# A change to a kernel

A Trainium2 kernel in Tile. Each change is traced through the code before it is run; then its result is given, and at the end why.

## The inputs

From the reference program:

~~~python
D_MODEL = 2048
BATCH = 1
SEQ = 256
DEPTH = 1
SSM_WIDTH = D_MODEL // 2
SSM_GROUP = 16
SSM_GROUPS = SSM_WIDTH // SSM_GROUP
SSM_STATE = 64
ATTN_WIDTH = D_MODEL - SSM_WIDTH
HEAD_DIM = 128
N_HEADS = ATTN_WIDTH // HEAD_DIM
DILATED_BRANCHES = ((128, 1), (512, 4), (2048, 16))
FFN_HIDDEN = ((8 * D_MODEL + 3 * 256 - 1) // (3 * 256)) * 256
IN_PROJ_WIDTH = SSM_WIDTH + 3 * ATTN_WIDTH
N_MOD = 6
DT_MIN = 1e-3
DT_MAX = 1e-1
NORM_EPS = 1e-6
MASK_VALUE = -1e30
DEPTH_2 = 2
GRID_W = 64
CTX_LEN = 256
ROPE_THETA = 10000.0
Q_BLOCK = 128
LN_EPS = 1e-6
RMS_EPS = 1e-6
A_HEADS = 8
A_Q_LORA = 768
A_KV_LORA = 512
A_NOPE = 128
A_ROPE = 64
A_V = 128
A_SCALE = (A_NOPE + A_ROPE) ** -0.5
B_HEADS = 8
B_KV_HEADS = 2
B_GROUP = B_HEADS // B_KV_HEADS
B_HEAD_DIM = 128
B_SCALE = B_HEAD_DIM ** -0.5
A_WIDTH = A_HEADS * A_V
B_WIDTH = B_HEADS * B_HEAD_DIM
ATTN_WIDTH_2 = A_WIDTH + B_WIDTH
C_EXPAND = 2
C_WIDTH = C_EXPAND * D_MODEL
C_GROUPS = 16
N_EVEN = (DEPTH_2 + 1) // 2
def setup_inputs(seed=0):
    out = dict(first_inputs(seed))
    for name, value in second_inputs(seed + 1).items():
        if name != "x":
            out[name + "_2"] = value
    return out
def setup_inputs(seed=0):
    import zlib
    import numpy as np
    out = dict(_drawn_inputs(seed))
    spreads = {}
    factors = {'norm1_w': 8.0,
     'ssm_a_re': 64.0,
     'ssm_a_im': 64.0,
     'ssm_log_dt': 64.0,
     'ssm_b_re': 64.0,
     'ssm_b_im': 64.0,
     'ssm_c_re': 64.0,
     'ssm_c_im': 64.0,
     'q_norm_w': 8.0,
     'k_norm_w': 8.0,
     'norm2_w': 8.0,
     'ctx_2': 8.0,
     'c_ctx_2': 5.682,
     'ada_b_2': 8.0,
     'ln_b_2': 4.135,
     'w_in_attn_2': 3.416,
     'wq_b_2': 8.0,
     'q_lora_norm_2': 8.0,
     'kv_lora_norm_2': 8.0,
     'wkv_b_2': 5.081,
     'q_norm_b_2': 24.734,
     'k_norm_b_2': 26.119,
     'w_out_attn_2': 3.517}
    for name, (base, spread) in spreads.items():
        noise = np.random.default_rng([zlib.crc32(name.encode()), seed]).standard_normal(out[name].shape)
        drawn = base * np.exp(spread * noise) if base else spread * noise
        out[name] = __import__('jax').numpy.asarray(drawn.astype(out[name].dtype))
    for name, factor in factors.items():
        out[name] = (out[name] * factor).astype(out[name].dtype)
    return out
~~~

## The kernel

This version passes the check below. Parts that the changes do not touch are left out, as marked.

~~~python
from contextlib import ExitStack
import concourse.bass as bass
import concourse.tile as tile
from concourse import mybir
from concourse._compat import with_exitstack
F32 = mybir.dt.float32
F32R = mybir.dt.float32r
I32 = mybir.dt.int32
AF = mybir.ActivationFunctionType
ALU = mybir.AluOpType
AX = mybir.AxisListType
PSUM = bass.MemoryType.PSUM
# ... lines 13 to 16 left out
ALPHA = 2.0 ** 0.5
# ... lines 18 to 30 left out
class Lane:
# ... lines 32 to 58 left out
    def finish(self):
        while not self.done:
            self._next()
@with_exitstack
def kernel_body(ctx: ExitStack, tc: tile.TileContext, A, out, stop=None, dump=None):
    nc = tc.nc
    V, S, G, PE, SY = nc.vector, nc.scalar, nc.gpsimd, nc.tensor, nc.sync
    const = ctx.enter_context(tc.tile_pool(name="const", bufs=1))
    wp = ctx.enter_context(tc.tile_pool(name="wp", bufs=1))
    sl = ctx.enter_context(tc.tile_pool(name="sl", bufs=1))
    wk = ctx.enter_context(tc.tile_pool(name="wk", bufs=1))
# ... lines 70 to 74 left out
    def uname(s):
        count[0] += 1
        return f"{s}_{count[0]}"
    def slab(shape, dt=F32):
        return sl.tile(shape, dt, name=uname("sl"), tag="sl", bufs=NSLAB)
    BUFS = {"wa": 3, "wb": 2, "wc": 2, "wd": 2}
    def w2(shape, tag="wa"):
        return (s2 if tag == "wd" else wk).tile(shape, F32, name=uname(tag), tag=tag, bufs=BUFS[tag])
    def small(shape, tag, dt=F32, bufs=3):
        return wk.tile(shape, dt, name=uname(tag), tag="st_" + tag + "_".join(map(str, shape)), bufs=bufs)
    def junk_tile():
        return wk.tile([128, 512], F32, name=uname("jk"), tag="jk", bufs=1)
    def ps_mm():
        return pp.tile([128, 512], F32, name=uname("mm"), tag="mm", bufs=4)
    def ps_tp():
        return pp.tile([128, 512], F32, name=uname("tp"), tag="tp", bufs=2)
    def ps_at():
        return pp.tile([128, 512], F32, name=uname("at"), tag="at", bufs=2)
    ident = const.tile([128, 128], F32)
# ... lines 94 to 96 left out
    def mm(o, l, r, start, stop):
        PE.matmul(o, l, r, start=start, stop=stop)
# ... lines 99 to 109 left out
    S.activation(out=condT[:, 0:16], in_=pc0[:, 0:16], func=AF.Silu)
# ... lines 111 to 115 left out
        V.tensor_scalar(out=w, in0=src, scalar1=float(scale), scalar2=EPS, op0=ALU.mult, op1=ALU.add)
        V.tensor_scalar(out=yi, in0=w.bitcast(I32), scalar1=1, scalar2=None, op0=ALU.logical_shift_right)
        V.tensor_scalar(out=yi, in0=yi, scalar1=-1, scalar2=0x5F3759DF, op0=ALU.mult, op1=ALU.add)
        V.tensor_scalar(out=w, in0=w, scalar1=-0.5, scalar2=None, op0=ALU.mult)
# ... lines 120 to 130 left out
    def split(src, hi, lo):
        S.copy(hi, src)
        V.tensor_sub(lo, src, hi.bitcast(F32))
    def transposes(src, n, nt, evac):
        cpb = 512 // (nt * 128)
        for c0 in range(0, n, cpb):
            m = min(cpb, n - c0)
            b = ps_tp()
            for c in range(m):
                for t in range(nt):
                    o = (c * nt + t) * 128
                    PE.transpose(b[:, o:o + 128], src(c0 + c, t), ident)
            evac(b[:, 0:m * nt * 128].rearrange("p (c n) -> p c n", c=m), c0, m)
    lanes = {}
# ... lines 145 to 149 left out
        raw = wp.tile([128, 2, 512], F32, name=uname("raw"), tag="raw", bufs=NRAW)
# ... lines 151 to 154 left out
        raw = wp.tile([128, 2, 512], F32, name=uname(tag), tag=tag, bufs=3)
# ... lines 156 to 158 left out
        raw = wp.tile([128, 2, 512], F32, name=uname("raw"), tag="raw", bufs=NRAW)
# ... lines 160 to 163 left out
        wh = wp.tile([128, 2, 512], F32R, name=uname("wh"), tag="wh", bufs=3)
# ... lines 165 to 168 left out
        ps = [ps_mm() for _ in range(2)]
# ... lines 170 to 178 left out
    def gemm(parts, W, r0, nk, c0, n, korder=None, stagger=0):
        ps = [ps_mm() for _ in parts]
        cols = c0 if isinstance(c0, list) else [(c0, n)]
        ks = korder or list(range(nk))
        held = []
# ... lines 184 to 198 left out
        return wp.tile([128, 1024], F32, name=uname("acc"), tag="acc", bufs=2)
    def ada_add(acc, raw, vec, kk, first=False):
# ... lines 201 to 226 left out
            raw = wp.tile([128, 2, 512], F32, name=uname("raw"), tag="raw", bufs=NRAW)
# ... lines 228 to 233 left out
    def to_cols(dsts, half, add, mul=None):
# ... lines 235 to 251 left out
    def ada_pe(W, bc, i, chunks, dst, add, mul=None):
# ... lines 253 to 276 left out
    g1, g2, gl, gf = [], [], [], []
# ... lines 278 to 282 left out
        def cols(dsts, add, mul=None):
# ... lines 284 to 296 left out
        for dsts, i, add in (((shl, shc), 0, 0.0), ((scl, scc), 1, 1.0)):
# ... lines 298 to 320 left out
    def modulate(act, xn, s_col, sh_col, ns, k0):
        cur = {}
        def evac(b, c0, m):
            if c0 == 0:
                cur["f"] = slab([128, 4, 256])
# ... lines 326 to 332 left out
    sp = b1.enter_context(tc.tile_pool(name="sp", bufs=1))
# ... lines 334 to 336 left out
    def load_x(src, t, h):
        xt = slab([128, 1024])
        SY.dma_start(xt, src[0, t * 128:(t + 1) * 128, h * 1024:(h + 1) * 1024])
        return xt
    uT = []
    def ssm():
        pool32 = []
        for _ in range(2):
            big = slab([32, 8, 128])
            pool32 += [big[:, i] for i in range(8)]
        s32 = pool32.pop
        are, aim = s32(), s32()
        SY.dma_start(are, A["ssm_a_re"][0].rearrange("(gg g2) n -> gg (g2 n)", g2=2))
        SY.dma_start(aim, A["ssm_a_im"][0].rearrange("(gg g2) n -> gg (g2 n)", g2=2))
        dtl = sp.tile([32, 2], F32, name=uname("dt"))
        SY.dma_start(dtl, A["ssm_log_dt"].rearrange("o (gg g2) -> (o gg) g2", g2=2))
        dt = sp.tile([32, 2], F32, name=uname("dt"))
        S.activation(out=dt, in_=dtl, func=AF.Exp)
# ... lines 355 to 366 left out
        for g in range(2):
            c = slice(64 * g, 64 * g + 64)
            V.tensor_scalar(out=mag[:, c], in0=are[:, c], scalar1=dt[:, g:g + 1], scalar2=None, op0=ALU.mult)
            V.tensor_scalar(out=ang[:, c], in0=aim[:, c], scalar1=dt[:, g:g + 1], scalar2=None, op0=ALU.mult)
        S.activation(out=mag, in_=mag, func=AF.Exp)
        trig = []
        BIG = 12582912.0
        for quarter in (0.25, 0.0):
            k = ts(ang, 1.0 / TWO_PI, ALU.mult, quarter, ALU.add)
            ts(k, BIG, ALU.add, o=k)
            ts(k, BIG, ALU.subtract, o=k)
# ... lines 378 to 385 left out
            trig.append(tt(r, mag, ALU.mult, o=r))
# ... lines 387 to 390 left out
        tt(den, t0, ALU.add, o=den)
        V.reciprocal(out=den, in_=den)
        nr = ts(abr, -1.0, ALU.add)
        zr = tt(nr, are, ALU.mult)
        tt(abi, aim, ALU.mult, o=t0)
        tt(zr, t0, ALU.add, o=zr)
        tt(zr, den, ALU.mult, o=zr)
        tt(nr, aim, ALU.mult, o=t0)
        zi = tt(abi, are, ALU.mult, o=nr)
        tt(zi, t0, ALU.subtract, o=zi)
        tt(zi, den, ALU.mult, o=zi)
        yield 1.5
        sm = sp.tile([128, 4, 32], F32, name="ssm_cols")
        b = ps_tp()
        for i, s in enumerate((abr, abi, zr, zi)):
            PE.transpose(b[:, i * 32:(i + 1) * 32], s, ident[0:32, 0:32])
# ... lines 407 to 410 left out
        def square(sr, si, dr, di):
            V.tensor_tensor(out=tmp[:, 0], in0=sr, in1=sr, op=ALU.mult)
            V.tensor_tensor(out=tmp[:, 1], in0=si, in1=si, op=ALU.mult)
            V.tensor_tensor(out=dr, in0=tmp[:, 0], in1=tmp[:, 1], op=ALU.subtract)
# ... lines 415 to 417 left out
        V.tensor_scalar(out=co[:, 1, 0], in0=co[:, 0, 1], scalar1=-1.0, scalar2=None, op0=ALU.mult)
# ... lines 419 to 421 left out
        def products(half):
            gs = slice(16 * half, 16 * half + 16)
            prt = [slab([128, 4, 256]) for _ in range(2)]
            pr = [prt[j // 4][:, j % 4] for j in range(8)]
            prs.append(pr)
            bre, bim = bb[:, half, 0], bb[:, half, 1]
            t1 = sp.tile([128, 256], F32, name=uname("ssm_t1"), tag="ssm_t1")
            def cmul(dr, di, ar, ai, br, bi):
# ... lines 430 to 433 left out
                V.tensor_tensor(out=dr, in0=dr, in1=t1, op=ALU.subtract)
# ... lines 435 to 442 left out
        def expand_b(half):
            bl = []
            for comp in range(2):
                ex = sp.tile([128, 16, 4, 2, 16], F32, name=uname("ssm_us"), tag="ssm_us", bufs=2)
                for j in range(4):
                    for g in range(2):
                        S.activation(out=ex[:, :, j, g], in_=prs[half][2 * j + comp].rearrange("p (g c) -> p g c", c=16),
                                     func=AF.Copy, scale=maskb[:, g:g + 1])
                bt = sp.tile([128, 16, 128], F32, name=uname("ssm_bl"), tag="ssm_bl", bufs=2)
                for q in range(4):
                    b = ps_tp()
                    for i in range(4):
                        PE.transpose(b[:, i * 128:(i + 1) * 128],
                                     ex[:, 4 * q + i].rearrange("p j g c -> p (j g c)"), ident)
                    S.copy(bt[:, 4 * q:4 * q + 4].rearrange("p g n -> p (g n)"), b)
                bl.append(bt)
                yield 0.5
            bls.append(bl)
        def expand_c(half):
            cl = []
            for comp in range(2):
                cx = w2([128, 4, 2, 64], "wb")
                for g in range(2):
                    S.activation(out=cx[:, :, g], in_=cn[:, comp, 4 * half:4 * half + 4], func=AF.Copy,
                                 scale=maskb[:, 2 + 2 * comp + g:3 + 2 * comp + g])
                ct = sp.tile([128, 4, 128], F32, name=uname("ssm_cl"), tag="ssm_cl", bufs=2)
                b = ps_tp()
                for kk in range(4):
                    PE.transpose(b[:, kk * 128:(kk + 1) * 128], cx[:, kk].rearrange("p g n -> p (g n)"), ident)
                S.copy(ct.rearrange("p k n -> p (k n)"), b)
                cl.append(ct)
                yield 0.5
            cls.append(cl)
        NT = 128
        def load(half, q):
            us = sp.tile([128, 16, NT], F32, name=uname("ssm_us"), tag="ssm_us", bufs=2)
            t0 = q * NT
            for j in range(4):
# ... lines 481 to 483 left out
                for i in range(4):
                    d = us[32 * j:32 * j + 32].rearrange("p (k i) n -> p i k n", i=4)[:, i]
                    copy = V.tensor_copy if half == q == 0 and i % 2 else S.copy
                    copy(d[:, :, z:NT], uT[half][32 * i:32 * i + 32, :, t0 + z - j:t0 + NT - j])
            return us
        def inputs(half, us):
            hq = sp.tile([128, 2, 16, NT], F32, name=uname("ssm_h"), tag="ssm_h", bufs=2)
            for comp in range(2):
                for g4 in range(4):
                    b = ps_at()
                    for g in range(4):
                        mm(b[:, g * NT:(g + 1) * NT], bls[half][comp][:, 4 * g4 + g], us[:, 4 * g4 + g], True, True)
                    S.copy(hq[:, comp, 4 * g4:4 * g4 + 4].rearrange("p g n -> p (g n)"), b)
            return hq
        def scan(half, q, hq, prev):
            cof = co[:, :, :, 16 * half:16 * half + 16]
            for m in range(NT // 4):
                cur = hq[:, :, :, 4 * m:4 * m + 4]
                for c in range(2):
                    tq = sp.tile([128, 2, 16, 4], F32, name=uname("ssm_tq"), tag="ssm_tq", bufs=2)
# ... lines 504 to 509 left out
        def outputs(half, q, hq):
            b = ps_at()
            for kk in range(4):
                for i in range(4):
                    for comp in range(2):
                        mm(b[32 * i:32 * i + 32, kk * NT:(kk + 1) * NT], cls[half][comp][:, kk, 32 * i:32 * i + 32],
                           hq[:, comp, 4 * kk + i], comp == 0, comp == 1)
            for kk in range(4):
                y_ = uT[half][:, kk, q * NT:(q + 1) * NT]
                V.scalar_tensor_tensor(out=y_, in0=y_, scalar=colv[:, C_D + 4 * half + kk:C_D + 4 * half + kk + 1],
# ... lines 520 to 526 left out
        for n, (half, q) in enumerate(runs):
            if q == 0:
                prev = sp.tile([128, 2, 16, 4], F32, name=uname("ssm_car"), tag="ssm_car")
                G.memset(prev, 0.0)
            else:
                car = sp.tile([128, 2, 16, 4], F32, name=uname("ssm_car"), tag="ssm_car")
# ... lines 533 to 541 left out
            prev = yield from scan(half, q, hq, prev)
            if q == 0:
                yield from expand_c(half)
            outputs(half, q, hq)
# ... lines 546 to 549 left out
    def ada_tiles(g, i, dst):
# ... lines 551 to 553 left out
        acc = (w2([128, 512]) if i else ada_acc())[:, 0:n]
        c0 = i * D + k0 * 128
        for r in range(0, ND, m):
            raw = wp.tile([128, m, n], F32, name=uname("raw"), tag="raw", bufs=NRAW)
            SY.dma_start(raw, w_ada[r * 128:(r + m) * 128, c0:c0 + n].rearrange("(k p) n -> p k n", p=128))
# ... lines 559 to 563 left out
        V.tensor_tensor(out=o, in0=b[:, 0:k1 - k0], in1=bcol[:, i * ND + k0:i * ND + k1], op=ALU.add)
# ... lines 565 to 572 left out
    def u_tiles(g):
        k0, k1 = groups[g]
        for k2 in range(k0, k1, 2):
            for n in range(2):
                raw = full_tile(w_in[k2 * 128:(k2 + 2) * 128, n * 512:(n + 1) * 512], 512)
                for k in range(k2, k2 + 2):
                    for t in range(2):
                        mm(ups[n][t], xT[k // 4][:, k % 4, t * 128:(t + 1) * 128], raw[:, k % 2], k == 0, k == ND - 1)
                yield
    def qkv_tiles(n, g0, g1, bank):
        k0, k1 = groups[g0][0], groups[g1 - 1][1]
        o = [bank() for _ in range(2)]
        for k2 in range(k0, k1, 2):
            raw = full_tile(w_in[k2 * 128:(k2 + 2) * 128, 1024 + n * 512:1024 + (n + 1) * 512], 512)
            for k in range(k2, k2 + 2):
                for t in range(2):
                    mm(o[t], xT[k // 4][:, k % 4, t * 128:(t + 1) * 128], raw[:, k % 2], k == k0, k == k1 - 1)
            yield
        if g0 == 0:
            qkv[n] = slab([128, 2, 512])
# ... lines 593 to 598 left out
    def in_tiles(g):
        yield from u_tiles(g)
        for n in SIDE[g]:
            yield from qkv_tiles(n, g, g + 1, ps_at)
    def turns(*gens):
        first, others = gens[0], list(gens[1:])
        for _ in first:
# ... lines 606 to 608 left out
        for g in others:
            for _ in g:
# ... lines 611 to 622 left out
    V.tensor_reduce(out=s1, in_=ss, axis=AX.X, op=ALU.add)
# ... lines 624 to 626 left out
    rd = w2([128, 2, 128], "wc")
    for t in range(2):
        S.activation(out=rd[:, t], in_=ident, func=AF.Copy, scale=r[:, t:t + 1])
    for c0 in range(0, ND, 2):
        b = ps_tp()
        for c in range(2):
            for t in range(2):
                o = (c * 2 + t) * 128
                k = c0 + c
                mm(b[:, o:o + 128], xs[t][k // 8][:, (k % 8) * 128:(k % 8 + 1) * 128], rd[:, t], True, True)
        if c0 % 4 == 0:
            xT.append(slab([128, 4, 256]))
        S.copy(xT[-1][:, c0 % 4:c0 % 4 + 2], b.rearrange("p (c n) -> p c n", c=2))
    for _ in first:
        pass
    bb = slab([128, 2, 2, 256])
    cn = slab([128, 2, 8, 64])
    def params():
        rows = w2([128, 512], "wb")
# ... lines 646 to 655 left out
        ):
            SY.dma_start(rows[r0:r0 + n, 0:128], src)
            yield
        SY.dma_start(rows[0:96, 128:256], A["ada_b_2"].rearrange("o (r p) -> (o r) p", p=128))
        yield
        pcol = ps_tp()
        PE.transpose(pcol[:, 0:128], rows[:, 0:128], ident)
        PE.transpose(pcol[:, 128:256], rows[:, 128:256], ident)
        S.copy(colv[:, C_N2:NCOL], pcol[:, C_N2:NCOL])
        S.copy(bcol[:, 96:192], pcol[:, 128:224])
        S.activation(out=condT[:, 16:48], in_=pcol[:, 16:48], func=AF.Silu)
        S.mul(qsc, pcol[:, C_QN:C_QN + 1], float(128.0 ** -0.5))
        SY.dma_start(maskb, A["k_mask"])
        for i, n in enumerate(("re", "im")):
            for half in range(2):
                SY.dma_start(bb[:, half, i].rearrange("p (g c) -> p g c", c=16),
                             A["ssm_b_" + n][0, 32 * half:32 * half + 32].rearrange("(gg g2) n c -> (g2 n) gg c", g2=2))
            SY.dma_start(cn[:, i], A["ssm_c_" + n][0].rearrange("(kk g) c n -> (g c) kk n", g=8))
            yield
        SY.dma_start(negd, A["k_negd"])
        SY.dma_start(cnt, A["k_cnt"])
    lanes["ssm"] = Lane(ssm())
    rate["ssm"] = 0.0
    lanes["ssm"].hold = "prep"
    ups = [[ps_mm() for _ in range(2)] for _ in range(2)]
# ... lines 681 to 683 left out
    rate["ada"] = T["ada0"]
    for g in range(2, len(groups)):
        turns(ada_group(g), in_tiles(g - 1))
    lanes["ssm"].until("prep")
    lanes["ssm"].hold = None
    rate["ssm"] = 0.0
    turns(in_tiles(len(groups) - 1))
    uT += [slab([128, 4, 256]) for _ in range(2)]
    yT = uT
    for nt in range(2):
        ust = [w2([128, 512]) for _ in range(2)]
# ... lines 695 to 699 left out
    rate["ada"] = T["ada"]
    rate["ssm"] = T["ssm"]
    lanes["ssm"].advance(0.01)
    def rest(n):
        done = sum(n in SIDE[g] for g in range(len(groups)))
        for _ in qkv_tiles(n, done, len(groups), ps_mm):
            tick()
    def normed(i, nt):
# ... lines 708 to 719 left out
        o = slab([128, 4, 256])
# ... lines 721 to 725 left out
    def scores(hd, qT, kT):
        qt, kt = qT[:, hd % 4], kT[:, hd % 4]
        b = ps_tp()
        mm(b[:, 0:256], qt[:, 128:256], kt, True, True)
        mm(b[:, 256:384], qt[:, 0:128], kt[:, 0:128], True, True)
        s = w2([128, 384], "wb")
        V.scalar_tensor_tensor(out=s, in0=negd, scalar=float(2.0 ** -(hd + 1)), in1=b[:, 0:384],
                               op0=ALU.mult, op1=ALU.add)
        nm = small([128, 2], "nm2")
        V.tensor_reduce(out=nm[:, 0:1], in_=s[:, 0:256], axis=AX.X, op=ALU.max, negate=True)
        V.tensor_reduce(out=nm[:, 1:2], in_=s[:, 256:384], axis=AX.X, op=ALU.max, negate=True)
        ls = small([128, 2], "ls2")
        for j, c in ((0, slice(0, 256)), (1, slice(256, 384))):
# ... lines 739 to 742 left out
        V.reciprocal(out=rl, in_=ls)
        for j, c in ((0, slice(0, 256)), (1, slice(256, 384))):
            S.activation(out=s[:, c], in_=s[:, c], func=AF.Copy, scale=rl[:, j:j + 1])
        return s
    def values(hd, s):
        vt = [qkv[4 + hd // 4][:, t, (hd % 4) * 128:(hd % 4 + 1) * 128] for t in range(2)]
        pb = ps_tp()
        PE.transpose(pb[:, 0:128], s[:, 256:384], ident)
        PE.transpose(pb[:, 128:256], s[:, 0:128], ident)
        PE.transpose(pb[:, 256:384], s[:, 128:256], ident)
        pT = w2([128, 384], "wc")
        S.copy(pT, pb[:, 0:384])
        ob = ps_tp()
        mm(ob[:, 0:256], vt[0], pT[:, 0:256], True, False)
        mm(ob[:, 128:256], vt[1], pT[:, 256:384], False, True)
        if hd % 4 == 0:
            ya.append(slab([128, 4, 256]))
        S.copy(ya[-1][:, hd % 4], ob[:, 0:256])
    by_pe = {p_: 4 - T["pe"] + i for i, p_ in enumerate(T["pe_at"])}
    def step(p_):
        if p_ in by_pe:
            for _ in ada_pe(w_ada, 0, 4, [by_pe[p_]], sc2, 1.0, C_N2):
                tick()
    for nt in range(2):
# ... lines 767 to 782 left out
    x = [slab([128, 1024]) for _ in range(4)]
    xq = lambda t, nt: x[nt][:, t * 512:(t + 1) * 512]
    rq = lambda g, nt: g[nt // 2][:, (nt % 2) * 512:(nt % 2 + 1) * 512]
    for nt in range(4):
        ps = gemm_full(ya, w_out[1024:2048], nt * 512, 512, 8)
# ... lines 788 to 791 left out
    lanes["ssm"].finish()
    rate["ada"] = T["ada2"]
    ysp, z = Act(4), Act(4)
    for i in range(2):
        S.activation(out=yT[i], in_=yT[i], func=AF.Gelu_apprx_tanh)
        if not T["glu"]:
            add_split(ysp, yT[i], slab)
    if dump:
        dump("ygelu", yT[0].rearrange("p k n -> p (k n)"))
    for nt in range(2):
# ... lines 802 to 805 left out
        sg = [w2([128, 512]) for _ in range(2)]
        for t in range(2):
            S.activation(out=sg[t], in_=ps[t], func=AF.Sigmoid)
        zt = slab([128, 4, 256])
        def ev_z(b, c0, m):
            V.tensor_tensor(out=zt[:, c0:c0 + m], in0=b, in1=yT[nt][:, c0:c0 + m], op=ALU.mult)
        transposes(lambda c, t: sg[t][:, c * 128:(c + 1) * 128], 4, 2, ev_z)
        if T["wos"]:
            z.hi_t.append(zt)
        else:
            add_split(z, zt, slab)
    lanes["ada"].until("g1")
    ssq = [small([128, 4], "ssq") for _ in range(2)]
    xn = []
    for nt in range(4):
        ps = gemm([(z, 0), (z, 1)], w_out, 0, 8, nt * 512, 512, stagger=3 * (nt == 3))
        for t in range(2):
            m_ = xq(t, nt)
            xin = w2([128, 512])
            SY.dma_start(xin, A["x"][0, t * 128:(t + 1) * 128, nt * 512:(nt + 1) * 512])
            V.tensor_tensor(out=m_, in0=ps[t], in1=m_, op=ALU.add)
            V.tensor_tensor(out=m_, in0=m_, in1=rq(g1, nt), op=ALU.mult)
            V.tensor_tensor(out=m_, in0=m_, in1=xin, op=ALU.add)
            junk = junk_tile()
            S.activation(out=junk, in_=xq(t, nt), func=AF.Square, accum_out=ssq[t][:, nt:nt + 1])
            if nt == 3:
                s1 = small([128, 1], "s1")
                V.tensor_reduce(out=s1, in_=ssq[t], axis=AX.X, op=ALU.add)
                r = rsqrt(s1, 1.0 / D, [128, 1])
                o = [slab([128, 1024]) for _ in range(2)]
# ... lines 836 to 841 left out
                xn.append(o)
    lanes["ada"].until("m2")
    del lanes["ssm"]
# ... lines 845 to 847 left out
    if stop == "x1":
        SY.dma_start(out[0, 0:128, 0:1024], x[0])
        return
    b2 = ExitStack()
    s2 = b2.enter_context(tc.tile_pool(name="s2", bufs=1))
    NS2 = 17
    def slab2(shape, dt=F32):
        return s2.tile(shape, dt, name=uname("s2"), tag="s2", bufs=NS2)
    def scaled(xv, t, r, sub, dst=None):
        o = dst or [slab([128, 1024]) for _ in range(2)]
        for nt in range(4):
            d, i = o[nt // 2][:, (nt % 2) * 512:(nt % 2 + 1) * 512], xv(t, nt)
            V.tensor_scalar(out=d, in0=i, scalar1=sub, scalar2=r, op0=ALU.subtract, op1=ALU.mult)
        return o
    def ln_apply(xv, stats, dst=None):
        o = []
        for t in range(2):
# ... lines 865 to 867 left out
            o.append(scaled(xv, t, r, mv[:, 0:1], dst and dst[t]))
        return o
    def bstats(xv):
        res = []
        for t in range(2):
            s_ = wk.tile([128, 4, 6], F32, name=uname("bst"), tag="bst", bufs=6)
            for nt in range(4):
                V.bn_stats(out=s_[:, nt], in_=xv(t, nt))
            res.append(s_)
        return res
    h2 = modulated(lambda c, t: xn[t][c // 8][:, (c % 8) * 128:(c % 8 + 1) * 128], sc2, sh2, slab2)
    def context(act):
# ... lines 880 to 882 left out
        for t in range(2):
            st = wk.tile([128, 4, 6], F32, name=uname("bst"), tag="bst", bufs=6)
# ... lines 885 to 893 left out
        for c in range(0, ND, 4):
            modulate(act, lambda c, t: cx[t][c // 8][:, (c % 8) * 128:(c % 8 + 1) * 128], scc, shc, slab2, c)
            yield 3.0
    rate["ada"] = 0.5
    wg, wu, wd = A["w_ffn_gate"][0], A["w_ffn_up"][0], A["w_ffn_down"][0]
    base = 0
    for np_, parts in enumerate((6, 5)):
        gT = Act(4)
        for j in range(base, base + parts):
            ps = gemm([(h2, 0), (h2, 1)], wg, 0, ND, j * 512, 512)
            sg = [w2([128, 512]) for _ in range(2)]
            for t in range(2):
                S.activation(out=sg[t], in_=ps[t], func=AF.Silu)
            ps = gemm([(h2, 0), (h2, 1)], wu, 0, ND, j * 512, 512)
            for t in range(2):
                V.tensor_tensor(out=sg[t], in0=sg[t], in1=ps[t], op=ALU.mult)
            ns = slab2 if j - base < 4 else slab
            gh, gl_ = ns([128, 4, 256], F32R), ns([128, 4, 256], F32R)
            gT.hi_t.append(gh)
            gT.lo_t.append(gl_)
# ... lines 914 to 916 left out
            transposes(lambda c, t: sg[t][:, c * 128:(c + 1) * 128], 4, 2, ev_g)
        if np_ == 0:
            lanes["ada"].until("g2")
        last = np_ == 1
        if last:
            lanes["ada"].until("ml")
            hc = Act(4)
            lanes["cx"] = Lane(context(hc))
            rate["cx"] = T["cx"]
        st = [wk.tile([128, 4, 6], F32, name=uname("bst"), tag="bst", bufs=6) for _ in range(2)]
        for nt in range(4):
            ps = gemm([(gT, 0), (gT, 1)], wd, base * 512, parts * 4, nt * 512, 512)
            for t in range(2):
                tmp = w2([128, 512], "wb")
# ... lines 931 to 937 left out
    if stop == "x2":
        SY.dma_start(out[0, 0:128, 0:1024], x[0])
# ... lines 940 to 942 left out
    lanes["cx"].finish()
    hl = modulated(lambda c, t: xn[t][c // 8][:, (c % 8) * 128:(c % 8 + 1) * 128], scl, shl, slab2)
    wi = A["w_in_attn_2"][0]
    lat, both_ = [(hl, 0), (hl, 1)], [(hc, 0), (hc, 1)]
    ckv = [slab([128, 2, 512]) for _ in range(2)]
    kvb = [slab([128, 2, 512]) for _ in range(2)]
    kpe = s2.tile([128, 4, 2, 64], F32, name="kpe")
    def keys(i, parts):
        ps = gemm(parts, wi, 0, ND, 768, 512)
        for t in range(2):
            S.copy(ckv[i][:, t], ps[t])
        ps = gemm(parts, wi, 0, ND, [(1280, 64), (2368, 256)], 320)
        for t in range(2):
            S.copy(kpe[:, 2 * i + t, 0], ps[t][:, 0:64])
            S.copy(kvb[i][:, t, 0:256], ps[t][:, 64:320])
        ps = gemm(parts, wi, 0, ND, 2624, 256)
# ... lines 959 to 963 left out
    qb = [slab([128, 1024]) for _ in range(2)]
    for nt in range(2):
        ps = gemm(two, wi, 0, ND, 1344 + nt * 512, 512)
        for t in range(2):
            S.copy(qb[t][:, nt * 512:(nt + 1) * 512], ps[t])
    cq = [slab([128, 768]) for _ in range(2)]
    for c0, n in ((0, 512), (512, 256)):
        ps = gemm(two, wi, 0, ND, c0, n)
        for t in range(2):
            S.copy(cq[t][:, c0:c0 + n], ps[t][:, 0:n])
    ropa = s2.tile([128, 2, 2, 32], F32, name="ropa")
    ropb = s2.tile([128, 2, 2, 64], F32, name="ropb")
    SY.dma_start(ropa, A["k_ropa"])
    SY.dma_start(ropb, A["k_ropb"])
    nr = s2.tile([128, 2, 128], F32, name="nr")
    qnr, knr = nr[:, 0], nr[:, 1]
    SY.dma_start(qnr, A["q_norm_b_2"].to_broadcast([128, 128]))
    SY.dma_start(knr, A["k_norm_b_2"].to_broadcast([128, 128]))
    def rope(view, tab, t, nh, nf):
# ... lines 983 to 985 left out
        co_, si_ = bc(tab[:, t, 0]), bc(tab[:, t, 1])
        t1, t2 = (w2([128, nh, nf], "wc") for _ in range(2))
        V.tensor_tensor(out=t1, in0=x1, in1=si_, op=ALU.mult)
        V.tensor_tensor(out=t2, in0=x2, in1=si_, op=ALU.mult)
        V.tensor_tensor(out=x1, in0=x1, in1=co_, op=ALU.mult)
        V.tensor_tensor(out=x2, in0=x2, in1=co_, op=ALU.mult)
        V.tensor_tensor(out=x1, in0=x1, in1=t2, op=ALU.subtract)
        V.tensor_tensor(out=x2, in0=x2, in1=t1, op=ALU.add)
# ... lines 994 to 996 left out
        for i, c0 in enumerate(range(0, n, w)):
# ... lines 998 to 1005 left out
        V.tensor_scalar(out=src, in0=src, scalar1=rsqrt(s1, 1.0 / n, [128, 1]), scalar2=None, op0=ALU.mult)
    def scaled_act(act, dst_h, dst_l, b, c, col):
        S.activation(out=dst_h, in_=b, func=AF.Copy, scale=col)
        V.scalar_tensor_tensor(out=dst_l, in0=b, scalar=col, in1=dst_h.bitcast(F32), op0=ALU.mult, op1=ALU.subtract)
# ... lines 1010 to 1020 left out
    kbT = slab2([128, 2, 512])
    qbT = [slab2([128, 4, 256]) for _ in range(2)]
    def prep():
        for t in range(4):
            head_norm(kb_head(t), 2, knr)
            yield 1.0
            if t >= 2:
                rope(kb_head(t), ropb, t - 2, 2, 64)
                rope(kpe[:, t, 0:1], ropa, t - 2, 1, 32)
                yield 1.0
            V.tensor_copy(kpe[:, t, 1], kpe[:, t, 0])
# ... lines 1032 to 1055 left out
    def gate(nt):
        ps = gemm(two, wi, 0, ND, 2880 + nt * 512, 512)
        sg = [w2([128, 512]) for _ in range(2)]
        for t in range(2):
            S.activation(out=sg[t], in_=ps[t], func=AF.Silu)
        g = gaT[nt] = slab([128, 4, 256])
        def ev_ga(b, c0, m):
            S.copy(g[:, c0:c0 + m], b)
        transposes(lambda c, t: sg[t][:, c * 128:(c + 1) * 128], 4, 2, ev_ga)
    def probs(score, scale, t, tag):
        b = ps_at()
        score(b, t)
        nm = small([128, 1], "nm")
        V.tensor_reduce(out=nm, in_=b, axis=AX.X, op=ALU.max)
        V.tensor_scalar(out=nm, in0=nm, scalar1=-float(scale), scalar2=None, op0=ALU.mult)
        p = w2([128, 512], tag)
        ls = small([128, 1], "ls")
        S.activation(out=p, in_=b, func=AF.Exp, scale=float(scale), bias=nm, accum_out=ls)
        V.reciprocal(out=ls, in_=ls)
        V.tensor_scalar(out=p, in0=p, scalar1=ls, scalar2=None, op0=ALU.mult)
        return p
    def weighted(hd, ps_, vt):
        if hd % 4 == 0:
            ymh[hd // 4] = slab2([128, 4, 256], F32R)
            yml[hd // 4] = slab2([128, 4, 256], F32R)
        pT = []
        for t in range(2):
            pb = ps_tp()
            for k in range(4):
                PE.transpose(pb[:, k * 128:(k + 1) * 128], ps_[t][:, k * 128:(k + 1) * 128], ident)
            pT.append(w2([128, 512], "wc"))
            S.copy(pT[t], pb)
        ob = ps_tp()
        for t in range(2):
            for k in range(4):
                mm(ob[:, t * 128:(t + 1) * 128], vt(k), pT[t][:, k * 128:(k + 1) * 128], k == 0, k == 3)
        yf = w2([128, 256])
        V.tensor_tensor(out=yf, in0=ob[:, 0:256], in1=gaT[hd // 4][:, hd % 4], op=ALU.mult)
        split(yf, ymh[hd // 4][:, hd % 4], yml[hd // 4][:, hd % 4])
    def score_b(hd):
        def f(b, t):
            mm(b, qbT[hd // 4][:, hd % 4, t * 128:(t + 1) * 128], kbT[:, hd // 4], True, True)
        return f, lambda k: kvb[k // 2][:, k % 2, 256 + 128 * (hd // 4):384 + 128 * (hd // 4)], B_SCALE
    def score_a(hd):
        def f(b, t):
            q_ = slice(t * 128, (t + 1) * 128)
            mm(b, qnT[hd // 4][:, hd % 4, q_], knT[hd // 2][:, hd % 2], True, False)
            r_ = slice(64 * (hd % 2), 64 * (hd % 2) + 64)
            mm(b, qpT[r_, hd // 2, q_], kpT[r_], False, True)
# ... lines 1105 to 1111 left out
    def latent():
        for i in range(2):
            ckT.hi_t.append(slab2([128, 2, 512], F32R))
            ckT.lo_t.append(slab2([128, 2, 512], F32R))
# ... lines 1116 to 1119 left out
        for i, n in ((0, 4), (1, 2)):
            cqT.hi_t.append(slab2([128, n, 256], F32R))
            cqT.lo_t.append(slab2([128, n, 256], F32R))
# ... lines 1123 to 1128 left out
        kp = slab2([128, 512])
        bk = ps_tp()
        for t in range(4):
            PE.transpose(bk[:, t * 128:(t + 1) * 128], kpe[:, t].rearrange("p a f -> p (a f)"), ident)
# ... lines 1133 to 1138 left out
    def latent_kv(nt):
        ps = gemm(tok4, wkv, 0, 4, nt * 512, 512)
        knT[nt] = slab2([128, 2, 512])
        stg = [w2([128, 2, 256]) for _ in range(2)]
# ... lines 1143 to 1149 left out
    def latent_q(nt):
        ps = gemm(tok2, wq, 0, 6, nt * 384, 384)
        stg = []
        for t in range(2):
            s_ = w2([128, 384])
# ... lines 1155 to 1159 left out
            stg.append(s_)
        if nt % 2 == 0:
            qnT[nt // 2] = slab2([128, 4, 256])
# ... lines 1163 to 1168 left out
    def heads(*hs):
        for hd in hs:
            f, vt, scale = score_b(hd - 8) if hd >= 8 else score_a(hd)
            p = []
            for t in range(2):
                p.append(probs(f, scale, t, "wb" if hd % 2 else "wd"))
                yield 1.0
            flush()
            pending.append((hd, p, vt))
            yield 1.0
    lanes["at"] = Lane(prep())
    rate["at"] = T["prep"]
    gate(2)
    gate(3)
    lanes["at"].finish()
    lanes["at"] = Lane(heads(*range(8, 16)))
    rate["at"] = T["hb"]
# ... lines 1186 to 1188 left out
    va = [slab([128, 8, 128]) for _ in range(4)]
    for nt in range(4):
        latent_kv(nt)
    lanes["at"].finish()
    flush()
    lanes["ada"].hold = None
    qpT = slab2([128, 4, 256])
    rate["at"] = T["ha"]
    for nt in range(4):
        latent_q(nt)
        if nt:
            lanes["at"].finish()
        lanes["at"] = Lane(heads(2 * nt, 2 * nt + 1))
    lanes["at"].finish()
    flush()
    def norm_rows(i):
        res = []
        for src in (A["ln_g_2"], A["ln_b_2"]):
            r = [slab([128, 1024]) for _ in range(2)]
            for h in range(2):
                SY.dma_start(r[h], src[i:i + 1, h * 1024:(h + 1) * 1024].to_broadcast([128, 1024]))
            res.append(r)
        return res
    def residual(ps, nt, t, grow, stats, scale=ALPHA):
        tmp = w2([128, 512], "wb")
        V.tensor_tensor(out=tmp, in0=ps[t], in1=rq(grow, nt), op=ALU.mult)
        if scale == 1.0:
            V.tensor_tensor(out=xq(t, nt), in0=xq(t, nt), in1=tmp, op=ALU.add)
        else:
            V.scalar_tensor_tensor(out=xq(t, nt), in0=xq(t, nt), scalar=scale, in1=tmp, op0=ALU.mult, op1=ALU.add)
        if stats:
            V.bn_stats(out=stats[t][:, nt], in_=xq(t, nt))
    def post_norm(t, stats, rows_, after=None):
        lg, lb = rows_
        mv = small([128, 2], "mv")
        V.bn_aggr(out=mv, in_=stats[t])
        r = rsqrt(mv[:, 1:2], 1.0, [128, 1])
        sm = small([128, 4], "sm")
        for nt in range(4):
            v = xq(t, nt)
            V.scalar_tensor_tensor(out=v, in0=v, scalar=mv[:, 0:1], in1=rq(lg, nt), op0=ALU.subtract, op1=ALU.mult)
        for nt in range(4):
            v = xq(t, nt)
            V.scalar_tensor_tensor(out=v, in0=v, scalar=r, in1=rq(lb, nt), op0=ALU.mult, op1=ALU.add,
                                   accum_out=sm[:, nt:nt + 1])
            if after:
                after(t, nt)
        return sm
    def ln_sums(t, sm):
        m = small([128, 2], "lnm")
        V.tensor_reduce(out=m[:, 0:1], in_=sm, axis=AX.X, op=ALU.add)
        V.tensor_scalar(out=m[:, 0:1], in0=m[:, 0:1], scalar1=-1.0 / D, scalar2=None, op0=ALU.mult)
        sq = small([128, 4], "lnq")
        for nt in range(4):
            junk = junk_tile()
            S.activation(out=junk, in_=xq(t, nt), func=AF.Square, bias=m[:, 0:1], accum_out=sq[:, nt:nt + 1])
        v = small([128, 1], "lnv")
        V.tensor_reduce(out=v, in_=sq, axis=AX.X, op=ALU.add)
        r = rsqrt(v, 1.0 / D, [128, 1])
        V.tensor_tensor(out=m[:, 1:2], in0=m[:, 0:1], in1=r, op=ALU.mult)
        o = [slab([128, 1024]) for _ in range(2)]
        for nt in range(4):
            S.activation(out=o[nt // 2][:, (nt % 2) * 512:(nt % 2 + 1) * 512], in_=xq(t, nt), func=AF.Identity,
                         scale=r, bias=m[:, 1:2])
        return o
    ym.hi_t, ym.lo_t = ymh, yml
    lanes["ada"].until("gl")
    rows0 = norm_rows(0)
    st = [wk.tile([128, 4, 6], F32, name=uname("bst"), tag="bst", bufs=6) for _ in range(2)]
    bst1 = wk.tile([128, 4, 6], F32, name=uname("bst"), tag="bst", bufs=6)
    for nt in range(4):
        if nt == 3:
            lanes["ada"].until("mf")
            lanes["ada"].hold = "mf"
        ps = gemm([(ym, 0), (ym, 1)], A["w_out_attn_2"][0], 0, ND, nt * 512, 512,
                  korder=list(range(8, 16)) + list(range(8)), stagger=3 * (nt == 3))
        for t in range(2):
            residual(ps, nt, t, gl, st)
            if nt == 3 and t == 0:
                xn = [ln_sums(0, post_norm(0, st, rows0))]
    post_norm(1, st, rows0, lambda t, nt: V.bn_stats(out=bst1[:, nt], in_=xq(t, nt)))
    mv = small([128, 2], "mv")
    V.bn_aggr(out=mv, in_=bst1)
    xn.append(scaled(xq, 1, rsqrt(mv[:, 1:2], 1.0, [128, 1]), mv[:, 0:1]))
    lanes["ada"].hold = None
    lanes["ada"].debt = -6.0
    if dump:
        dump("x3", x[0])
    if stop == "x3":
        SY.dma_start(out[0, 0:128, 0:1024], x[0])
# ... lines 1279 to 1340 stand in the diff
        for nt in range(4):
            ps = gemm([(yf_, 0), (yf_, 1)], wof, half * 2048, ND, nt * 512, 512, stagger=3 * (last and nt == 3))
            for t in range(2):
                if not last:
                    S.copy(part[nt][:, t], ps[t])
                    continue
                residual(ps, nt, t, gf, st, 1.0)
                if nt == 3:
                    post_norm(t, st, rows1, emit)
    b2.close()
_INS = ["x", "c", "w_ada", "b_ada", "norm1_w", "w_in", "ssm_a_re", "ssm_a_im", "ssm_log_dt", "ssm_b_re",
        "ssm_b_im", "ssm_c_re", "ssm_c_im", "ssm_d", "ssm_w_glu", "q_norm_w", "k_norm_w", "w_out", "norm2_w",
        "w_ffn_gate", "w_ffn_up", "w_ffn_down", "c_2", "ctx_2", "c_ctx_2", "ada_w_2", "ada_b_2", "ln_g_2",
        "ln_b_2", "w_in_attn_2", "wq_b_2", "q_lora_norm_2", "kv_lora_norm_2", "wkv_b_2", "q_norm_b_2",
        "k_norm_b_2", "w_out_attn_2", "w_in_fourier_2", "w_out_fourier_2"]
_OUTS = [((1, 256, 2048), "float32")]
def _constants():
    import numpy as np
    p = np.arange(128)
    c = {"k_ident": np.eye(128), "k_ones": np.ones((128, 128))}
    d1 = 128 + p[:, None] - np.arange(256)[None, :]
    d0 = p[:, None] - p[None, :]
    d = np.concatenate([d1, d0], axis=1)
    n = ((d >= 0) & (d <= 128)).astype(int) + ((d >= 0) & (d % 4 == 0)) + ((d >= 0) & (d % 16 == 0))
    c["k_cnt"] = n
    c["k_negd"] = np.where(n > 0, -d.astype(np.float64), -1e33)
    mb = np.stack([p // 64 == 0, p // 64 == 1], 1).astype(np.float64)
    mc = np.stack([p // 16 % 2 == 0, p // 16 % 2 == 1], 1).astype(np.float64)
    c["k_mask"] = np.concatenate([mb, mc, -mc], axis=1)
    f32 = np.float32
    tok = np.arange(256)
    r, col = (tok // 64).astype(f32), (tok % 64).astype(f32)
    for name, nf in (("k_ropa", 16), ("k_ropb", 32)):
        inv = np.power(f32(10000.0), -np.arange(nf, dtype=f32) / f32(nf)).astype(f32)
        ang = np.concatenate([r[:, None] * inv, col[:, None] * inv], axis=-1)
        t = np.stack([np.cos(ang), np.sin(ang)], 1)
# ... lines 1377 to 1385 stand in the diff
    import concourse.tile as _tile
    from concourse import mybir as _mybir
    from concourse.bass_utils import run_bass_kernel_spmd as _run
    nc = _bacc.Bacc("TRN2", target_bir_lowering=False, num_devices=1)
# ... lines 1390 to 1395 stand in the diff
    shape, dtype = _OUTS[0]
    o = nc.dram_tensor("out_0_dram", shape, _mybir.dt.from_np(_np.dtype(dtype)), kind="ExternalOutput").ap()
    with _tile.TileContext(nc) as tc:
        kernel_body(tc, args, o)
    r = _run(nc, [arrays], core_ids=[0])
    return r.results[0]["out_0_dram"]
~~~

## The check

Each version is built for the chip and then run in the instruction-level simulator with its race detector on. The run must end, and the outputs must be finite and agree with the reference within bounds. A version can fail by a data race, a semaphore race, a deadlock, NaN or inf, wrong values, a read of memory that it has not written, or a refusal by the build. The simulator fills memory that was never written with NaN and refuses most reads of bytes that still belong to an earlier tile. Tile gives a tile its slot at its first write; tiles of one tag take their slots in the order in which the code first writes them, while other ready work may be reordered; a deadlock over slots is found when the kernel is built.

## Change 1, to the kernel above

~~~diff
--- before.py
+++ after.py
@@ -1279,62 +1279,89 @@
         b2.close()
         return
     hf_ = modulated(lambda c, t: xn[t][c // 8][:, (c % 8) * 128:(c % 8 + 1) * 128], scf, shf, slab2)
-    dfa, dfb = slab2([128, 2, 2, 256]), kpe.rearrange("p a b c -> p (a b c)").rearrange("p (a b) -> p a b", a=2)
-    SY.dma_start(dfa, A["k_dft"][:, 0:2])
-    SY.dma_start(dfb, A["k_dft"][:, 2])
-    dft = [dfa[:, 0], dfa[:, 1], dfb]
+    dfh, dfl = slab2([128, 4, 256], F32R), slab([128, 4, 256], F32R)
+    for i in range(2):
+        tab = w2([128, 2, 256], "wc")
+        SY.dma_start(tab, A["k_dft"][:, i])
+        split(tab, dfh[:, 2 * i:2 * i + 2], dfl[:, 2 * i:2 * i + 2])
+    alt = s2.tile([128, 1], F32R, name="alt")
+    altf = s2.tile([128, 1], F32, name="altf")
+    SY.dma_start(altf, A["k_alt"])
+    S.copy(alt, altf)
     wf, wof = A["w_in_fourier_2"][0], A["w_out_fourier_2"][0]
     two = [(hf_, 0), (hf_, 1)]
     rows1 = None
     def emit(t, nt):
         SY.dma_start(out[0, t * 128:(t + 1) * 128, nt * 512:(nt + 1) * 512], xq(t, nt))
     for half in range(2):
+        if half:
+            lanes["ada"].finish()
+            for nt in range(4):
+                for t in range(2):
+                    residual([part[nt][:, i] for i in range(2)], nt, t, gf, None)
         yf_ = Act(4)
         for nt in range(4):
             col = half * 2048 + nt * 512
             ps = gemm(two, wf, 0, ND, col, 512)
-            us_ = [w2([128, 512]) for _ in range(2)]
+            uh = [wk.tile([128, 512], F32R, name=uname("wa"), tag="wa", bufs=BUFS["wa"]) for _ in range(2)]
+            ul = [wk.tile([128, 512], F32R, name=uname("wc"), tag="wc", bufs=BUFS["wc"]) for _ in range(2)]
             for t in range(2):
-                S.copy(us_[t], ps[t])
+                split(ps[t], uh[t], ul[t])
             ps = gemm(two, wf, 0, ND, 4096 + col, 512)
             sg = [w2([128, 512], "wb") for _ in range(2)]
             for t in range(2):
                 S.activation(out=sg[t], in_=ps[t], func=AF.Silu)
-            gt = slab([128, 4, 256])
-            def ev_gf(b, c0, m):
-                S.copy(gt[:, c0:c0 + m], b)
-            transposes(lambda c, t: sg[t][:, c * 128:(c + 1) * 128], 4, 2, ev_gf)
+            ath, atl = slab([128, 2, 512], F32R), slab([128, 2, 512], F32R)
+            for dc in range(2):
+                b = ps_at()
+                for grp in range(2):
+                    o = b[:, grp * 256:(grp + 1) * 256]
+                    c_ = slice(grp * 256 + dc * 128, grp * 256 + dc * 128 + 128)
+                    for t in range(2):
+                        mm(o, uh[t][:, c_], dfh[:, t], t == 0, False)
+                        mm(o, uh[t][:, c_], dfl[:, t], False, False)
+                        mm(o, ul[t][:, c_], dfh[:, t], False, t == 1)
+                b2_ = b.rearrange("p (g n) -> p g n", g=2)
+                for n0, n1, o0, o1 in ((0, 129, 0, 258), (129, 256, 258, 512)):
+                    h, l = (a[:, dc, o0:o1].rearrange("p (g n) -> p g n", g=2) for a in (ath, atl))
+                    split(b2_[:, :, n0:n1], h, l)
+            gate_t = []
+            for c0 in range(0, 4, 2):
+                b = ps_tp()
+                for c in range(2):
+                    for t in range(2):
+                        PE.transpose(b[:, (2 * c + t) * 128:(2 * c + t + 1) * 128],
+                                     sg[t][:, (c0 + c) * 128:(c0 + c + 1) * 128], ident)
+                gate_t.append(b.rearrange("p (m n) -> p m n", m=2))
+            b, b128 = ps_at(), ps_at()
+            for o, i, c_ in ((b[:, 0:258], 0, slice(0, 258)), (b[:, 258:512], 1, slice(258, 512))):
+                for dc in range(2):
+                    h, l = (a[:, 2 + dc, i * 128:(i + 1) * 128] for a in (dfh, dfl))
+                    mm(o, h, ath[:, dc, c_], dc == 0, False)
+                    mm(o, l, ath[:, dc, c_], False, False)
+                    mm(o, h, atl[:, dc, c_], False, dc == 1)
+            for dc in range(2):
+                mm(b128[0:1, 0:258], alt, ath[:, dc, 0:258], dc == 0, False)
+                mm(b128[0:1, 0:258], alt, atl[:, dc, 0:258], False, dc == 1)
+            pc = w2([128, 2, 129])
+            S.copy(pc, b[:, 0:258].rearrange("p (g n) -> p g n", g=2))
+            q_ = b[:, 258:512].rearrange("p (g n) -> p g n", g=2)
             yy = slab([128, 4, 256])
-            for grp in range(2):
-                at = w2([128, 2, 256], "wc")
-                b = ps_at()
-                for dc in range(2):
-                    for t in range(2):
-                        c_ = grp * 256 + dc * 128
-                        mm(b[:, dc * 256:(dc + 1) * 256], us_[t][:, c_:c_ + 128], dft[0][:, t], t == 0, t == 1)
-                S.copy(at.rearrange("p a n -> p (a n)"), b)
-                for mc in range(2):
-                    b = ps_at()
-                    m_ = slice(mc * 128, (mc + 1) * 128)
-                    for dc in range(2):
-                        mm(b[:, 0:129], dft[1][:, dc, m_], at[:, dc, 0:129], dc == 0, dc == 1)
-                    for dc in range(2):
-                        mm(b[:, 256:383], dft[2][:, dc, m_], at[:, dc, 129:256], dc == 0, dc == 1)
-                    pc = w2([128, 129])
-                    S.copy(pc, b[:, 0:129])
-                    y_ = yy[:, 2 * grp + mc]
-                    V.tensor_tensor(out=y_[:, 1:128], in0=pc[:, 1:128], in1=b[:, 256:383], op=ALU.subtract)
-                    V.tensor_tensor(out=y_[:, 255:128:-1], in0=pc[:, 1:128], in1=b[:, 256:383], op=ALU.add)
-                    S.copy(y_[:, 0:256:128], pc[:, 0:129:128])
-            V.tensor_tensor(out=yy, in0=yy, in1=gt, op=ALU.mult)
+            y4 = yy.rearrange("p (g m) n -> p g m n", g=2)
+            V.tensor_tensor(out=y4[:, :, 0, 1:128], in0=pc[:, :, 1:128], in1=q_, op=ALU.subtract)
+            V.tensor_tensor(out=y4[:, :, 1, 1:128], in0=pc[:, :, 1:128], in1=q_, op=ALU.add)
+            r_ = b128[0:1, 0:258].rearrange("p (g n) -> p g n", g=2)
+            for m in range(2):
+                S.copy(y4[:, :, m, 0:256:128], pc[:, :, 0:129:128])
+                S.copy(y4[:, :, m, 255:128:-1], y4[:, :, 1 - m, 1:128])
+            S.copy(y4[0:1, :, 1, 0:129], r_)
+            S.copy(y4[0:1, :, 1, 255:128:-1], r_[:, :, 1:128])
+            for g_ in range(2):
+                V.tensor_tensor(out=y4[:, g_], in0=y4[:, g_], in1=gate_t[g_], op=ALU.mult)
             add_split(yf_, yy, slab2)
         last = half == 1
         if last:
-            lanes["ada"].finish()
             rows1 = norm_rows(1)
-            for nt in range(4):
-                for t in range(2):
-                    residual([part[nt][:, i] for i in range(2)], nt, t, gf, None)
             st = [wk.tile([128, 4, 6], F32, name=uname("bst"), tag="bst", bufs=6) for _ in range(2)]
         else:
             part = [slab([128, 2, 512]) for _ in range(4)]
@@ -1377,9 +1404,18 @@
         c[name] = t.reshape(2, 128, 2, 2 * nf).transpose(1, 0, 2, 3)
     w = 2 * np.pi * (np.outer(tok, tok) % 256) / 256
     cos, sin = np.cos(w) / 16, np.sin(w) / 16
-    k = np.stack([np.concatenate([cos[:, 0:129], sin[:, 1:128]], 1), cos, sin])
-    c["k_dft"] = k.reshape(3, 2, 128, 256).transpose(2, 0, 1, 3)
+    k = np.stack([np.concatenate([cos[:, 0:129], sin[:, 1:128]], 1), np.concatenate([cos[:, 0:128], sin[:, 0:128]], 1)])
+    k = k.reshape(2, 2, 128, 256)
+    c["k_dft"] = k.transpose(2, 0, 1, 3)
+    c["k_alt"] = cos[0:128, 128:129]
     return {a: np.ascontiguousarray(b, dtype=np.float32) for a, b in c.items()}
+def _mirrored(ins):
+    import numpy as np
+    m = np.concatenate([np.arange(129), np.arange(255, 128, -1)])
+    ch = (np.arange(16)[:, None] * 256 + m).reshape(-1)
+    w = ins["w_in_fourier_2"]
+    return {"w_in_fourier_2": np.ascontiguousarray(np.concatenate([w[:, :, :4096], w[:, :, 4096:][:, :, ch]], axis=2)),
+            "w_out_fourier_2": np.ascontiguousarray(ins["w_out_fourier_2"][:, ch])}
 def kernel(**inputs):
     import numpy as _np
     import concourse.bacc as _bacc
@@ -1390,6 +1426,7 @@
     arrays, args = {}, {}
     named = {k: _np.ascontiguousarray(inputs[k]) for k in _INS}
     named.update(_constants())
+    named.update(_mirrored(named))
     for name, a in named.items():
         arrays[f"in_{name}_dram"] = a
         args[name] = nc.dram_tensor(f"in_{name}_dram", a.shape, _mybir.dt.from_np(a.dtype), kind="ExternalInput").ap()
~~~

### Trace

1. Hunks in order.
 - Setup: `dfh` (slab2, F32R), `dfl` (slab, F32R), two "wc" `tab` loads, and new s2 tiles `alt` and `altf`. The reuse of `kpe` as `dfb` goes.
 - Half loop: `lanes["ada"].finish()` and the part residuals move to the top of half 1.
 - Per nt: `us_` becomes `uh` ("wa") plus `ul` ("wc"). Slabs `ath` and `atl` appear. Two "at" banks serve stage one. The gate stays in two "tp" banks, and `b` and `b128` take "at" banks. `pc` is [128,2,129], and `yy` is filled through mirror copies.
 - Host: `k_dft` becomes [128,2,2,256], `k_alt` is [128,1], and `_mirrored` permutes the gate columns and the w_out rows.

2. Tables. `k.reshape(2, 2, 128, 256)` transposed by (2,0,1,3) gives [p, which, chunk, n]. `A["k_dft"][:, i]` is [128,2,256], the shape of `tab` and of `dfh[:, 2 * i:2 * i + 2]`. So `dfh[:, t]` holds cos 0..128 then sin 1..127 for tokens 128t+p. `dfh[:, 2 + dc]` holds cos 0..127 then sin 0..127 for channels 128dc+p. Both are written by `split` before any matmul. `altf` is written by its DMA and `alt` by `S.copy(alt, altf)`. Every element of `alt` is ±1/16. For dc=1 the value is (-1)^(128+p)/16, the same column, so one `alt` serves both trips.

3. Stage one, nt=0. For dc=0, grp=0, `o` is b[:,0:256] and `c_` is 0:128. Six matmuls run, with start only at t=0's first and stop only at t=1's last. grp=1 then writes 256:512 with its own start. Question: does that start damage the first half? The Trainium skill's PSUM page says the start clears bits over the bank's written quadrants and leaves the data. The group at 0:256 is already finished, and matmuls complete in program order. It closes. dc=1 uses channels 128:256 and 384:512 and the second "at" bank.

4. Evacuation. `b2_[:, :, 0:129]` goes to columns 0:258, which split as 2×129. `b2_[:, :, 129:256]` goes to 258:512, which splits as 2×127. All 512 columns of `ath[:, dc]` and `atl[:, dc]` are written for dc 0 and 1. `V.tensor_sub(lo, src, hi.bitcast(F32))` has one PSUM input and one SBUF input, which is legal.

5. Stage two. For i=0, M=128 and N=258, reading cos columns of both groups. For i=1, N=254, reading the sin columns. 258+254 = 512 floats = 2048 bytes, exactly one bank. The start at column 258 comes after the 0:258 group has ended. `b128[0:1, 0:258]` takes four matmuls into another bank, with start at dc=0 `ath` and stop at dc=1 `atl`. Its stationary operand is one F32R column. Is M=1 with float32r refused? The skill gives column tiles and the quadrant clear but no minimum of columns. The other rows of `b128` are never read. What the builder asks of float32r with an odd stationary count is not stated, so this stays a residual risk.

6. "at" slots. There are two. The dc=0 and dc=1 banks are read by their splits. `b` then waits for the dc=0 splits and `b128` for the dc=1 splits. For their input data those splits depend only on stage-one matmuls placed earlier; as first writes of `ath` and `atl` they also need slab slots. Among the "at" banks there is no cycle.

7. "tp" slots. Both gate banks stay live until `V.tensor_tensor(out=y4[:, g_], ...)`. No `ps_tp()` is printed between them, and the printed `mm` does not tick. A later gemm tick that wants a "tp" bank waits for a multiply whose inputs all come earlier in the program. This closes as a delay.

8. Values. Let P be cos·cos and Q be sin·sin. Chunk 0 partition p is channel p and equals P−Q at n=1..127. `m` maps position 129 to channel 255 and 255 to 129, so position 128+p is channel 256−p. There sin changes sign, giving P+Q as in `y4[:, :, 1, 1:128]`. For token 256−n, sin over tokens changes sign, so channel p takes P+Q, the other chunk's value at n. `y4[:, :, m, 255:128:-1]` reads `y4[:, :, 1 - m, 1:128]`: index 255 takes n=1 and 129 takes n=127. Columns 0 and 128 have Q=0 and come from `pc[:, :, 0:129:128]`. All 256 columns of both chunks are written.

9. Partition 0 of chunk 1 is position 128, channel 128. The general formula puts channel 0's value there. `S.copy(y4[0:1, :, 1, 0:129], r_)` and the reversed copy of `r_[:, :, 1:128]` replace columns 0..128 and 255..129. Does channel 0 need its mirror read first? The m=0 copy reads chunk 1 row 0 before `r_` overwrites it in program order, and Q is 0 at channel 0. Tile keeps that write after the read. It closes.

10. Permutation. `w[:, :, :4096]` stays natural for the input to the transform. The gate columns use `ch`, and so do the w_out rows, per group of 256. The gate offset `4096 + col` matches the half that was permuted. `gate_t[g]` holds chunks 2g and 2g+1 with columns (2c+t)·128, that is, [chunk, token], matching `y4[:, g_]`. The two [128,2,256] shapes agree.

11. Engine legality. The mirrored copies are 3-D with a step of −1 on the last dim. All operands are 4-byte and start at partition 0. Each VectorE op has at most one PSUM input: `pc` with `q_`, and `y4` with `gate_t`. GpSimd touches none of it.

12. "wa" has 3 slots: `uh` takes two and `pc` one, as `us_` and `pc` did before. "wc" has 2, and `ul` now holds both through the gate gemm, whose ticks may run the ada lane. Does that lane take "wc"? The deciding lines (201 to 276) are left out. Printed "wc" users are `rd`, `pT`, `rope` and `tab`, all outside that window. The `tab` tiles are read by `split` and freed before `ul`. Nothing printed closes a cycle.

13. Slabs. Printed holders in half 0 are x 4, gf 2, dfl 1, part 4, and ath, atl, yy 3, which is 14. NSLAB is left out. Before, half 1 could hold x 4, gf 2, part 4 and rows1 4, also 14. Now the part residuals precede the loop, so rows1 no longer coexists with part. s2 counts: hf_ 8, `dfh` 1, yf_ 8, making 17 = NS2. `alt` and `altf` add only small padded tiles.

14. Moved residuals. `part` is written in half 0 and read at the top of half 1. `gf` is complete after `finish()`. The step still applies ALPHA once, ahead of the final `residual(..., 1.0)`. `hf_` comes from `xn`, not `x`, so updating `x` early changes nothing in the half-1 gemms.

15. Precision. hi·hi, hi·lo and lo·hi are kept in both stages and only lo·lo is dropped. `alt` is a power of two, so the channel-128 row loses nothing from its missing low part.

16. Weighing. No certain fault was found. The riskiest new access is partition 0 of chunk 1, closed by `S.copy(y4[0:1, :, 1, 0:129], r_)` and its reversed companion. Left over are the one-column float32r stationary operand (build refusal) and "wc" held across ticks (deadlock). The forecast is a pass.

Verdict before the run: it passes the check (chance of passing: 78 in 100).

### Result

The version passed the check.

## Why change 1 passed

A near version deadlocked:

~~~text
DeadlockException: Deadlock detected!
Tile s2_3696_17130 (needed by I-17132, InstTensorTensor from kernel.py::133) is waiting for a slot of tag 's2' of pool 's2' (bufs=17); all of that tag's slots are held by s2_3376_15462, s2_3377_15463, s2_3381_15481, s2_3382_15482, s2_3386_15500, s2_3387_15501, s2_3391_15519, s2_3392_15520, s2_3393_15523, s2_3394_15524, s2_3467_15924, s2_3468_15925, s2_3545_16333, s2_3546_16334, s2_3625_16744, s2_3626_16745, s2_3695_17129.
Tile wh_3751_17415 (needed by I-17417, InstTensorCopy from kernel.py::132) is waiting for a slot of tag 'wh' of pool 'wp' (bufs=3); all of that tag's slots are held by wh_3722_17249, wh_3725_17267, wh_3748_17397.
[cut]
~~~

From that version to this one:

~~~diff
--- before.py
+++ after.py
@@ -1280,5 +1280,5 @@
         return
     hf_ = modulated(lambda c, t: xn[t][c // 8][:, (c % 8) * 128:(c % 8 + 1) * 128], scf, shf, slab2)
-    dfh, dfl = (slab2([128, 4, 256], F32R) for _ in range(2))
+    dfh, dfl = slab2([128, 4, 256], F32R), slab([128, 4, 256], F32R)
     for i in range(2):
         tab = w2([128, 2, 256], "wc")
~~~

The version could most easily have broken on the 17 slots of tag `s2` (`NS2 = 17`). `hf_` holds 8 tiles through the gate and input gemms of both halves, four high and four low. `yf_` needs 8 more, because each of four trips calls `add_split(yf_, yy, slab2)` and the output gemms read them all afterwards. That leaves one slot for the tables, and `dfh` takes it: 8 + 1 + 8 = 17. The other table is `slab([128, 4, 256], F32R)`, which draws on tag `sl`.

The near version put both tables in `s2`, making 18. Its message shows this. The holders are eight tiles from `s2_3376_15462` to `s2_3392_15520`, the adjacent pair `s2_3393_15523` and `s2_3394_15524`, then three pairs and the lone `s2_3695_17129`. They fit `hf_`, the two tables, three finished trips of `yf_` and the high tile of the fourth. The tile refused, `s2_3696_17130`, fits the fourth low tile. No slot can come free, since the tables are still needed in half 1 and `yf_` awaits its own last tile. The blocked `wh` tile is likely downstream.

The deciding rule is slot lifetime against `bufs`, from the code and the message. It is a build-time finding, so nothing reached a chip. The one-column float32r operand passed build and simulator only; on a chip it is not run.

The trace in hindsight. The forecast was right. Step 13 decided it with "hf_ 8, `dfh` 1, yf_ 8, making 17 = NS2", which the near version's 18 confirms. The same step's slab sum is false: "Printed holders in half 0 are x 4, gf 2, dfl 1, part 4, and ath, atl, yy 3, which is 14". `part` is first written after the nt loop, when `ath`, `atl` and `yy` are finished. The printed holders are 4 + 2 + 1 + 3 = 10 within a trip and 4 + 2 + 1 + 4 = 11 after it. The slab verdict rested on the left-out NSLAB, and step 12 on the left-out ada lines. The result settles both doubts for this build, and that the build accepts M=1 float32r.

To carry over. When a change adds tiles held across a loop to a tag whose `bufs` is already nearly filled, count the long-lived holders at the last allocation of the last trip, including every high and low split half, and see which tag each table draws on.
